# A change to a kernel

A Trainium2 kernel in raw Bass. Each change is traced through the code before it is run; then its result is given, and at the end why.

## The inputs

From the reference program:

~~~python
D_MODEL = 1024
BATCH = 1
SEQ = 256
DEPTH = 2
N_MIXERS = 2
N_ATTN_LAYERS = (DEPTH + 1) // 2
N_SSM_LAYERS = DEPTH // 2
HEAD_DIM = 64
N_HEADS = D_MODEL // (2 * HEAD_DIM)
Q_BLOCK = 128
REL_BUCKETS = 32
REL_MAX_DIST = 128
GROUP_CH = 16
GROUPS = D_MODEL // GROUP_CH
SSM_STATE = 64
SSM_CHUNK = 128
D_FF = 2816
FFN_RESIDUAL = 0.5
PLE_DIM = 256
N_NORMS = 8
RMS_EPS = 1e-6
NEG_INF = -1e30
DEPTH_2 = 1
N_Q_HEADS = 8
N_KV_HEADS = 2
WINDOW = 128
ATT_BLOCK = 128
N_BUCKETS = 32
MAX_DISTANCE = 128
REC_HEADS = 4
REC_KEY_DIM = 128
REC_VAL_DIM = 128
REC_CHUNK = 64
EPS = 1e-6
ATT_Q_W = N_Q_HEADS * HEAD_DIM
ATT_KV_W = N_KV_HEADS * HEAD_DIM
REC_K_W = REC_HEADS * REC_KEY_DIM
REC_V_W = REC_HEADS * REC_VAL_DIM
IN_W = ATT_Q_W + 2 * ATT_KV_W + 2 * REC_K_W + 2 * REC_V_W + 2 * D_MODEL
_drawn_inputs = setup_inputs
def setup_inputs(seed=0):
    out = dict(first_inputs(seed))
    for name, value in second_inputs(seed + 1).items():
        if name != "x":
            out[name + "_2"] = value
    return out
def setup_inputs(seed=0):
    import zlib
    import numpy as np
    out = dict(_drawn_inputs(seed))
    spreads = {}
    factors = {'ssm_lam_re': 64.0,
     'ssm_b_re': 2.856,
     'ssm_b_im': 2.865,
     'ssm_c_re': 2.846,
     'ssm_c_im': 2.875,
     'ssm_b_glu': 8.0,
     'rel_bias_2': 3.139,
     'norm_ffn1_2': 6.564,
     'norm_mix_2': 4.636,
     'attn_sinks_2': 64.0,
     'rec_norm_2': 34.198,
     'norm_ffn2_2': 6.859,
     'norm_ple_2': 64.0,
     'w_ple_gate_2': 2.921}
    for name, (base, spread) in spreads.items():
        noise = np.random.default_rng([zlib.crc32(name.encode()), seed]).standard_normal(out[name].shape)
        drawn = base * np.exp(spread * noise) if base else spread * noise
        out[name] = __import__('jax').numpy.asarray(drawn.astype(out[name].dtype))
    for name, factor in factors.items():
        out[name] = (out[name] * factor).astype(out[name].dtype)
    return out
~~~

## The kernel

This version passes the check below. Parts that the changes do not touch are left out, as marked.

~~~python
import math
from contextlib import ExitStack
import numpy as np
import concourse.bass as bass
from concourse import mybir
D = 1024
S = 256
FF = 2816
NF = FF // 128
U = 2048
HU = U // 2
NRAW = 2
# ... lines 13 to 23 left out
ATTN_AT, PLE_AT, GLU_AT, MIX_AT = 66, (164, 322, 518), 240, 398
N_HALF = 528
N_SET = 13
POST = (1, 2, 3, 4, 5, 6, 7, 8)
GATED = (4, 6, 8, 12)
DEFER = (1,)
GATES = (3, 7, 11)
HELD = (0,)
STARTS = (0, 2, 4, 6, 8, 10)
FOLDED = STARTS + GATES
PLACED, STORED = 5, 12
ROW_G1 = {1: 0, 2: 2, 3: 3, 4: 4, 5: 5, 6: 9, 7: 10, 8: 11}
ROW_G2 = {1: 1, 5: 6, 9: 12, 12: 13}
ROW_GLU = (7, 8)
COL_G = 9
N_COLS = COL_G + 72
# ... lines 40 to 46 left out
LO, HI = slice(0, 512), slice(512, D)
# ... lines 48 to 53 left out
LAST.update(v0=ATTN_AT + 3, v2=ATTN_AT + 17, v3=ATTN_AT + 23, wo=ATTN_AT + 31, glu1=GLU_AT + 11, glu2=GLU_AT + 15, w_out=MIX_AT + 53)
LAST.update({f"proj{i}": PLE_AT[i] + 1 for i in range(3)})
LAST.update({f"gate{i}": PLE_AT[i] + 9 for i in range(3)})
QK_AT = [(4 if h < 6 else 6) + 2 * h for h in range(8)]
# ... lines 58 to 76 left out
def counts(per):
    base = [0]
    for n in per:
        base.append(base[-1] + 2 * n)
    return lambda k, h, i=None: base[k] + h * per[k] + (per[k] if i is None else i + 1)
N_SQ1 = [2 * (k in POST) for k in range(N_SET)]
# ... lines 83 to 90 stand in the diff
n_x = counts([0] + [2] * 12)
n_r1 = counts([int(k in POST) for k in range(N_SET)])
n_two = counts([0 if k in FOLDED else 2 for k in range(N_SET)])
n_one = counts([1] * N_SET)
n_tr = counts([1 if k == PLACED else 0 if k == STORED else 2 for k in range(N_SET)])
n_part = counts([2 * (k in GATED) for k in range(N_SET)])
n_ev = counts([0 if k in (PLACED, STORED) else 2 for k in range(N_SET)])
# ... lines 98 to 100 left out
    def wait_ge(self, s, n):
        if self.seen.get(id(s), 0) < n:
            self.seen[id(s)] = n
            self.e.wait_ge(s, n)
class Weave:
# ... lines 106 to 118 left out
    def finish(self, task):
# ... lines 120 to 130 left out
def program(nc, w, rows, cols, pT, b1c, ssm_s, ssm_b, ssm_c, ssm_cc, oh, idn, eo, x, out, scr):
    f32, f32r, i32 = mybir.dt.float32, mybir.dt.float32r, mybir.dt.int32
    ALU, ACT, AX = mybir.AluOpType, mybir.ActivationFunctionType, mybir.AxisListType
    MUL, ADD, SUB, MAX, BYP = ALU.mult, ALU.add, ALU.subtract, ALU.max, ALU.bypass
    ctx = ExitStack()
    with ctx:
        def sb(name, shape, dt=f32):
            return ctx.enter_context(nc.sbuf_tensor(name, shape, dt))
        def sem(name):
            return ctx.enter_context(nc.semaphore(name))
# ... lines 141 to 143 left out
        X = sb("X", [128, 2, D])
        xn = sb("xn", [128, 2, D])
# ... lines 146 to 157 left out
        idt = sb("idt", [128, 128])
# ... lines 159 to 163 left out
        SC = sb("SC", [128, SW])
        PS = ctx.enter_context(nc.psum_tensor("PS", [128, 8, 512], f32))
# ... lines 166 to 179 left out
        def in128(a):
            return a.rearrange("p (b t) -> p b t", t=128)
        def turned(a):
            return in128(a)[:, :, ::-1]
# ... lines 184 to 188 left out
        s_raw = [sem(f"s_raw{i}") for i in range(NRAW)]
        s_first, s_hi0, s_lo0 = (sem(n) for n in ("s_first", "s_hi0", "s_lo0"))
        s_row = [sem(f"s_row{i}") for i in range(2)]
        l_x = [sem(f"l_x{i}") for i in range(2)]
        s_nil = sem("s_nil")
        l_id, l_b1, l_ct, l_snk, l_lam, l_eo = (sem("l_" + n) for n in ("id", "b1", "ct", "snk", "lam", "eo"))
        l_pr = sem("l_pr")
        l_tab = [sem(f"l_tab{k}") for k in range(2)]
        l_big = [sem(f"l_big{k}") for k in range(2)]
        s_scr = sem("s_scr")
        l_par = sem("l_par")
        l_bc = sem("l_bc")
        l_ca = sem("l_ca")
        s_out = sem("s_out")
        s_hi, s_lo, s_used, s_y, s_half = (sem(n) for n in ("s_hi", "s_lo", "s_used", "s_y", "s_half"))
        s_gu, s_silu, s_hm, s_hT, s_hhi, s_hlo = (sem(n) for n in ("s_gu", "s_silu", "s_hm", "s_hT", "s_hhi", "s_hlo"))
        s_sq, s_yg, s_ms, s_r1, s_X, s_r2, s_xn = (sem(n) for n in ("s_sq", "s_yg", "s_ms", "s_r1", "s_X", "s_r2", "s_xn"))
# ... lines 206 to 211 stand in the diff
            ("sc", "add", "max", "exp", "rc", "at", "pt", "aT", "av", "sq", "r", "on", "xt", "oh", "ol"))
        s_turn, s_rho, s_e1, s_rot, s_dec, s_sc, s_c0, s_k0, s_kt, s_wT, s_xr, m_gg, m_av2, m_sf = (
            sem(n) for n in ("s_turn", "s_rho", "s_e1", "s_rot", "s_dec", "s_sc", "s_c0", "s_k0", "s_kt", "s_wT", "s_xr", "m_gg", "m_av2", "m_sf"))
        s_vc, s_gc, s_sin, s_zc, s_zk, s_sp, s_kp, s_kb, s_wt, s_wl, s_cst = (
            sem(n) for n in ("s_vc", "s_gc", "s_sin", "s_zc", "s_zk", "s_sp", "s_kp", "s_kb", "s_wt", "s_wl", "s_cst"))
        s_perm, s_u, s_tg, s_in, s_st, s_ys, s_gelu, s_ghi, s_glo, s_z1, s_z2 = (
            sem(n) for n in ("s_perm", "s_u", "s_tg", "s_in", "s_st", "s_ys", "s_gelu", "s_ghi", "s_glo",
                             "s_z1", "s_z2"))
        m_lb, m_lexp, m_aT, m_zero, m_f, m_q, m_aq, m_ak, m_av, m_ii, m_rg, m_sg = (
            sem(n) for n in ("m_lb", "m_lexp", "m_aT", "m_zero", "m_f", "m_q", "m_aq", "m_ak", "m_av", "m_ii", "m_rg", "m_sg"))
        m_fs, m_sc, m_pq, m_kb, m_p, m_pp, m_tr, m_kT, m_s, m_S = (
            sem(n) for n in ("m_fs", "m_sc", "m_pq", "m_kb", "m_p", "m_pp", "m_tr", "m_kT", "m_s", "m_S"))
        m_x, m_ex, m_kd = (sem(n) for n in ("m_x", "m_ex", "m_kd"))
        w_mx, w_nm, w_dn, w_p = (sem(n) for n in ("w_mx", "w_nm", "w_dn", "w_p"))
        m_at, m_o, m_osq, m_or, m_on, m_ot, m_rec, m_rhi, m_rlo, m_gm, m_mg, m_phi, m_plo = (
            sem(n) for n in ("m_at", "m_o", "m_osq", "m_or", "m_on", "m_ot", "m_rec", "m_rhi", "m_rlo", "m_gm", "m_mg",
# ... lines 228 to 232 left out
        ms1, r1, ms2, r2 = ([[stat() for _ in range(2)] for _ in range(N_SET)] for _ in range(4))
        W_OF = [1.0] * N_SET
# ... lines 235 to 246 left out
        def tr_bank(k, h, kq):
            if k == 2:
                return ((0, 1), (6, 7))[h][kq]
            if k == 6:
                return ((2, 3), (6, 7))[h][kq]
            return ((0, 1), (2, 3))[h][kq] if k in (3, 7, 11) else ((4, 5), (6, 7))[h][kq]
# ... lines 253 to 258 left out
        big = [SC[:, 0:nh * 384].rearrange("p (h k) -> p h k", h=nh) for nh in b_nh]
        cut = Cut(16 * 384)
        q_t = cut(8 * S).rearrange("p (h t) -> p h t", h=8)
        k_t = cut(8 * S).rearrange("p (h t) -> p h t", h=8)
        vv = cut(2 * D).rearrange("p (h n) -> p h n", h=2)
# ... lines 264 to 269 stand in the diff
        o_place += [(phi[:, h, :], plo[:, h, :]) for h in range(2)]
        o_place += [(xhi[:, h, :], xlo[:, h, :]) for h in range(2)]
        a_s = [dict(sums=stat(4), nmx=stat(4), rc=stat(4), rl=stat(2), ss=stat(2), ms=stat(2), r=stat(2)) for _ in range(8)]
        RNG = ((0, 256), (256, 384))
        def o_bank(h):
            return h % 2
        def head_at(j, lag):
            return [SCORE_AT.index(j - lag)] if j - lag in SCORE_AT else []
# ... lines 278 to 364 left out
        def take_turns(k, steps, hooks={}, order=None):
            at = [0, 0]
            for i, h in enumerate(order or (ORDER_DEFER if k in DEFER else ORDER)):
                steps[at[h]](k, h)
                at[h] += 1
                if i in hooks:
                    hooks[i]()
            return at
# ... lines 373 to 375 left out
        def y_ready(q, k, h, low=False):
# ... lines 377 to 383 left out
        def sync(sp):
# ... lines 385 to 477 left out
            for h in range(2):
                for i, f in enumerate((LO, HI)):
                    q.wait_ge(s_xn, n_two(STORED, h, i))
                    sp.dma_start(out[0, 128 * h:128 * h + 128, f], xn[:, h, f]).then_inc(s_out, 16)
            sp.wait_ge(s_out, 64)
        def gpsimd(g):
            q = Waits(g)
            ms_n, own = [0], [0]
            def rstd(ms, r, ss, n, scale, eps, done):
                ms_n[0] += 1
                if n == 0:
                    g.tensor_scalar(ms, ss[:, 0:1], ss[:, 1:2], eps, ADD, ADD).then_inc(s_ms, 1)
                else:
                    g.tensor_scalar(ms, ss, scale, eps, MUL, ADD).then_inc(s_ms, 1)
# ... lines 492 to 496 left out
            def post_r(k, h):
                if k in POST:
                    if k == PLACED:
                        q.wait_ge(s_cst, 16)
                    q.wait_ge(s_sq, n_sq(k, h, N_SQ1[k] - 1))
                    rstd(ms1[k][h], r1[k][h], ss1[k][h], 0, None, 1e-6 / W_OF[k] ** 2, s_r1)
            def norm_r(k, h):
# ... lines 504 to 510 stand in the diff
                        norm_r(k, h)
                    return
                take_turns(k, (none, none, post_r, norm_r, none, none, none))
            def link(i, done=s_gc):
                if done is s_gc:
# ... lines 516 to 519 left out
            def clear():
                q.wait_ge(s_X, n_x(2, 1))
# ... lines 522 to 598 left out
        def scalar(a):
# ... lines 600 to 624 left out
            def linear(name, kts, head=1, tail=1, finish=None, there=None, n_fill=1):
                v0 = LAST[name] - kts + 1
                for ks in groups(kts, head, tail):
                    for k in ks:
                        use(v0 + k)
                        if there:
                            there(k)
                    if finish and ks[0] == 0:
                        finish()
                    ahead.done = v0 + ks[-1]
                    bg.fill(n_fill)
            def squares(k, h, cols=(0, 1)):
                if k not in POST:
                    return
                ss, y, sc = ss1[k][h], y_of(k, h), 1 / 32 if k in GATED else 1 / (32 * W_OF[k])
                q.wait_ge(s_sq, n_sq(k, h, 0) - 1)
                for i in cols:
                    f = (LO, HI)[i]
                    if k in GATED:
                        q.wait_ge(s_gated, n_part(k, h, i))
                    else:
                        y_ready(q, k, h, i == 0)
                    q.wait_ge(s_sq, n_sq(k, h, i) - 1)
                    a.activation(wk[:, f], y[:, f], ACT.Square, scale=sc, accum_out=ss[:, i:i + 1]).then_inc(s_sq, 1)
# ... lines 649 to 661 left out
            def squares2(k, h):
                ss = ss2[k][h]
                if k == 0:
                    q.wait_ge(l_x[h], 16)
                for i, f in enumerate((LO, HI)):
                    if k:
                        q.wait_ge(s_X, n_x(k, h, i))
                    q.wait_ge(s_sq, n_sq(k, h, N_SQ1[k] + i) - 1)
                    d = xn[:, h, f] if k in FOLDED else wk[:, f]
                    a.activation(d, X[:, h, f], ACT.Square, scale=1 / 16 if k in GATES else 1 / 32, accum_out=ss[:, i:i + 1]).then_inc(s_sq, 1)
            def evict_hi(k, h, kqs=(0, 1)):
                if k in (PLACED, STORED):
                    return
                for kq in kqs:
                    q.wait_ge(s_tr, n_tr(k, h, kq))
                    p = PS[:, tr_bank(k, h, kq), :].rearrange("p (k t) -> p k t", k=4)
                    a.activation(xhi[:, 4 * kq:4 * kq + 4, 128 * h:128 * h + 128], p, ACT.Copy).then_inc(s_xhi, 1)
            def none(k, h):
                pass
            steps = (none, squares, none, squares2, none, evict_hi, none)
            def settle(k, hooks={}):
                take_turns(k, steps, hooks)
# ... lines 684 to 763 left out
            def released(n):
                ahead.done = down_at(n, NF - 3)
                use(down_at(n, NF - 1))
                ahead.done = down_at(n, NF - 1)
            def ple_start(layer):
                q.wait_ge(l_pr, 16 * layer + 16)
                a.activation(phi[:, 0:2, :], pr_t, ACT.Copy).then_inc(s_phi, 1)
            def ple(layer):
                k = (3, 7, 11)[layer]
                v0 = LAST[f"proj{layer}"] - 1
                def projected(h):
                    if h:
                        q.wait_ge(s_used, LAST[f"proj{layer}"] + 1)
                    else:
                        q.wait_ge(s_y, LINEARS.index(f"proj{layer}") + 1)
                    a.activation(prj[:, h, :], flat(4 + 2 * h), ACT.Copy).then_inc(s_prj, 1)
# ... lines 780 to 791 left out
            def exponential(h):
                pr, sc = prs[h % 2], scs[h % 2]
# ... lines 794 to 797 left out
                for m in range(2):
                    for c, (l, z) in enumerate(RNG):
                        e = a.activation(pr[:, m, l:z], sc[:, m, l:z], ACT.Exp, bias=n4[:, m, c:c + 1], accum_out=s4[:, m, c:c + 1])
                e.then_inc(a_exp, 1)
            def turned_weights(h):
# ... lines 803 to 805 left out
                a.activation(turned(aTs[h % 2]), in128(PS[:, o_bank(h), 0:384]), ACT.Copy).then_inc(a_aT, 1)
# ... lines 807 to 810 left out
                    e = a.activation(at[:, 128 * c:128 * c + 128], PS[:, o_bank(h), 128 * c:128 * c + 128], ACT.Square,
                                     accum_out=a_s[h]["ss"][:, c:c + 1])
                e.then_inc(a_sq, 1)
# ... lines 814 to 844 stand in the diff
                    if j == 18:
                        values("v2", 2, slice(0, 256), slice(512, 768))
# ... lines 847 to 849 left out
                    half_unit(ATTN_AT + j)
# ... lines 851 to 853 left out
                for j in (30, 31):
                    use(ATTN_AT + j)
                ahead.done = ATTN_AT + 31
            def turns_():
# ... lines 858 to 862 left out
                a.activation(z_ar, z_den, ACT.Sin, scale=TWO_PI).then_inc(s_sin, 1)
# ... lines 864 to 880 left out
            def tables():
# ... lines 882 to 894 left out
                for i in range(0, 32, 2):
                    q.wait_ge(s_wT, i // 2 + 1)
                    a.activation(wl[:, i:i + 2, :, :], PS[:, 7, :].rearrange("p (i k n) -> p i k n", i=2, k=2), ACT.Copy).then_inc(s_wl, 1)
# ... lines 898 to 923 left out
            def mixers():
# ... lines 925 to 1038 left out
                q.wait_ge(s_used, v0[0] + 1)
                a.activation(ak, PS[:, 4 + n % 2, 0:S], ACT.Copy).then_inc(m_ak, 1)
                n += 1
                half_unit(v0[0] + 1, 0)
                q.wait_ge(s_used, v0[0] + 2)
                a.activation(avc, PS[:, 4 + n % 2, 0:S], ACT.Copy).then_inc(m_av, 1)
# ... lines 1045 to 1047 left out
                for c in range(4):
                    half_unit(v0[0], 2)
                    v0[0] += 1
                    if c == 1:
                        q.wait_ge(m_tr, 1)
                        a.activation(av, PS[:, 5, S:2 * S].rearrange("p (h n) -> p h n", h=2), ACT.Copy).then_inc(m_av, 1)
                q.wait_ge(s_used, v0[0])
                for h in range(2):
                    a.activation(ii[:, h, :], PS[:, h, :], ACT.Copy).then_inc(m_ii, 1)
                bg.add(states())
                for j in range(8):
                    while j < 2 and "d" not in done:
                        bg.fill()
                    if j in (4, 6):
                        q.wait_ge(s_used, pair())
                        a.activation(sgr[:, j - 4:j - 2, :], two(4 + n % 2), ACT.Tanh, scale=0.5).then_inc(m_rg, 1)
# ... lines 1064 to 1067 left out
                    q.wait_ge(s_used, pair())
# ... lines 1069 to 1071 left out
                    a.activation(sgm[j], two(4 + n % 2), ACT.Tanh, scale=0.5).then_inc(m_sg, 1)
# ... lines 1073 to 1076 left out
                bg.finish(outputs)
                a.activation(xhi[:, 2:4, :], gg[:, 2:4, :], ACT.Copy, scale=ct[:, 8:9]).then_inc(m_rhi, 1)
                for i in range(8):
# ... lines 1080 to 1083 left out
                    for j in (2 * i - 6, 2 * i - 5) if 3 <= i < 6 else ():
                        q.wait_ge(m_mg, j + 1)
                        a.activation(m_place[j][0], sgm[j][:, 0, :], ACT.Copy, scale=0.5).then_inc(m_phi, 1)
                q.wait_ge(s_used, v0[0])
                for j in (6, 7):
                    q.wait_ge(m_mg, j + 1)
                    a.activation(m_place[j][0], sgm[j][:, 0, :], ACT.Copy, scale=0.5).then_inc(m_phi, 1)
# ... lines 1091 to 1097 stand in the diff
            ffn(1)
            bg.drain()
            ple(0)
# ... lines 1101 to 1104 left out
            settle(5)
# ... lines 1106 to 1120 left out
        def vector(v):
# ... lines 1122 to 1147 left out
            def linear(name, kts, head=1, tail=1, finish=None, there=None, n_fill=1):
                v0 = LAST[name] - kts + 1
                for ks in groups(kts, head, tail):
                    for k in ks:
                        use(v0 + k)
                        if there:
                            there(k)
                    if finish and ks[0] == 0:
                        finish()
                    ahead.done = v0 + ks[-1]
                    bg.fill(n_fill)
# ... lines 1159 to 1164 left out
            def row_in(i):
                q.wait_ge(s_row[i % 2], 16 * (i // 2 + 1))
                return gr[:, i % 2, :]
            def gated(k, h, i):
# ... lines 1169 to 1175 left out
                v.scalar_tensor_tensor(y_of(k, h)[:, f], gate_of(k, h)[:, f], 1.0, z, ADD, MUL).then_inc(s_gated, 1)
            def yg_of(k, h):
                return y_of(k, h) if in_banks(k, h) else xn[:, h, :]
            def gated_times_g(k, h):
                y, g1 = y_of(k, h), row_in(ROW_G1[k])
                for i, f in enumerate((LO, HI)):
# ... lines 1182 to 1184 left out
                    v.tensor_tensor(yg_of(k, h)[:, f], y[:, f], g1[:, f], MUL).then_inc(s_yg, 1)
            def gate_or_low(k, h):
                if k in POST:
                    y, g1 = y_of(k, h), row_in(ROW_G1[k])
                    if k == PLACED:
                        q.wait_ge(s_cst, 16)
                    q.wait_ge(s_sq, n_sq(k, h, 0))
                    v.tensor_tensor(y[:, LO], y[:, LO], g1[:, LO], MUL).then_inc(s_yg, 1)
            def times_g(k, h):
                if k not in POST:
                    return
                y, g1 = y_of(k, h), row_in(ROW_G1[k])
                q.wait_ge(s_sq, n_sq(k, h, 1))
                v.tensor_tensor(y[:, HI], y[:, HI], g1[:, HI], MUL).then_inc(s_yg, 1)
            def add_x(k, h):
                if k == 0:
                    return
                if k == 1:
                    q.wait_ge(l_x[h], 16)
                else:
                    q.wait_ge(s_X, n_x(k - 1, h))
                if k in POST:
                    q.wait_ge(s_r1, n_r1(k, h))
                    q.wait_ge(s_yg, n_yg(k, h))
                    src, by = yg_of(k, h), r1[k][h]
                else:
                    src, by = y_of(k, h), W_OF[k]
                for i, f in enumerate((LO, HI)):
                    if k == STORED:
                        q.wait_ge(s_gated, n_part(k, h, i))
# ... lines 1215 to 1220 stand in the diff
                if k in (9, 10, 11):
                    q.wait_ge(s_tr, n_tr(k - 1, h))
                for f in (LO, HI):
                    v.scalar_tensor_tensor(xn[:, h, f], X[:, h, f], r2[k][h], g2[:, f], MUL, MUL).then_inc(s_xn, 1)
            def place_u(k, h):
                if k != PLACED:
                    return
                b = (4, 6)[h]
                q.wait_ge(s_tr, n_tr(k, h))
                for m in range(2):
                    v.transpose(xn[:, h, 512 * m:512 * m + 512], PS[:, b + m, :]).then_inc(s_u, 1)
            def evict_lo(k, h, kqs=(0, 1)):
                if k in (PLACED, STORED):
                    return
                for kq in kqs:
                    q.wait_ge(s_xhi, n_ev(k, h, kq))
                    p = PS[:, tr_bank(k, h, kq), :].rearrange("p (k t) -> p k t", k=4)
                    f = (slice(None), slice(4 * kq, 4 * kq + 4), slice(128 * h, 128 * h + 128))
                    v.tensor_tensor(xlo[f], p, xhi[f].bitcast(f32), SUB).then_inc(s_xlo, 1)
            def none(k, h):
                pass
            steps = (gate_or_low, times_g, add_x, none, norm, place_u, evict_lo)
# ... lines 1243 to 1328 left out
            def released(n):
                ahead.done = down_at(n, NF - 3)
                use(down_at(n, NF - 1))
                ahead.done = down_at(n, NF - 1)
# ... lines 1333 to 1359 left out
            def biased(h):
                sc = scs[h % 2]
                n4 = a_s[h]["nmx"].rearrange("p (m c) -> p m c", m=2)
                q.wait_ge(a_sc, h + 1)
# ... lines 1364 to 1370 stand in the diff
            def weighted(h):
                s, pr, at = a_s[h], prs[h % 2], ats[h % 2]
# ... lines 1373 to 1378 left out
                for c, (l, z) in enumerate(RNG):
# ... lines 1380 to 1382 left out
                for c, (l, z) in enumerate(RNG):
# ... lines 1384 to 1386 left out
            def head_normed(h):
# ... lines 1388 to 1390 left out
                for c in range(2):
                    e = v.scalar_tensor_tensor(xn[:, c, vc], PS[:, o_bank(h), 128 * c:128 * c + 128], s["r"][:, c:c + 1], g8, MUL, MUL)
                e.then_inc(a_on, 1)
            def head_lo(h):
# ... lines 1395 to 1402 stand in the diff
                        weighted(h)
                    for h in head_at(j, 7):
                        head_lo(h)
                    for h in head_at(j, 1):
                        biased(h)
                q.wait_ge(l_b1, 16)
# ... lines 1409 to 1414 stand in the diff
                        q.wait_ge(l_lam, 16)
                        v.tensor_tensor(lp[:, 0:64], lv[:, 0:64], lv[:, 64:128], MUL).then_inc(s_lam, 1)
                        v.tensor_tensor(lp[:, 64:128], lv[:, 128:192], lv[:, 192:256], MUL).then_inc(s_lam, 1)
                        q.wait_ge(s_lam, 2)
                        v.tensor_reduce(lam[:, 0:2], lp.rearrange("p (a b) -> p a b", a=2), AX.X, ADD).then_inc(s_lam, 1)
                    if j == 8:
# ... lines 1421 to 1423 left out
                        v.tensor_scalar(lam[:, 3:4], lam[:, 2:3], 0.2, None, ADD).then_inc(s_lam, 1)
                for j in (30, 31):
                    use(ATTN_AT + j)
                ahead.done = ATTN_AT + 31
# ... lines 1428 to 1545 left out
            def s5():
                q.wait_ge(s_rot, 1)
                def low(m, gs=(0, 1)):
# ... lines 1549 to 1603 left out
            def mixers():
# ... lines 1605 to 1779 left out
                for j in range(2):
                    pair()
                    for h in (2 * j, 2 * j + 1):
# ... lines 1783 to 1786 left out
                        v.tensor_scalar(kq[:, h, :], fq[:, h, :], -1.0, 1.0, MUL, ADD).then_inc(m_f, 1)
# ... lines 1788 to 1815 left out
                for i in range(8):
# ... lines 1817 to 1824 left out
                    for j in () if m else (j0, j0 + 1):
                        q.wait_ge(s_used, v0[0])
                        q.wait_ge(m_sg, j + 1)
                        v.scalar_tensor_tensor(sgm[j], sgm[j], 1.0, two(j), ADD, MUL).then_inc(m_gm, 1)
                    for j in () if m else (j0, j0 + 1):
                        q.wait_ge(m_gm, j + 1)
                        v.tensor_tensor(sgm[j][:, 0, :], sgm[j][:, 0, :], sgm[j][:, 1, :], ADD).then_inc(m_mg, 1)
# ... lines 1832 to 1834 left out
                linear("w_out", 8, tail=2)
            v.memset(nil, 0.0).then_inc(s_nil, 1)
            start(0)
# ... lines 1838 to 1844 stand in the diff
            ffn(1)
            bg.drain()
# ... lines 1847 to 1852 left out
            v.tensor_copy(perm.rearrange("p (s n) -> p s n", s=T), idt.rearrange("p (n s) -> p s n", s=T)).then_inc(s_perm, 1)
            take_turns(5, steps, order=ORDER_SUM)
# ... lines 1855 to 1873 left out
        def tensor(pe):
# ... lines 1875 to 1886 left out
            def run(parts, base, last, by_half=None, finish=None, step=2, between=None):
                for h in range(2):
# ... lines 1889 to 1906 left out
                    for low in (False, True) if by_half is not None and not h else (None,):
# ... lines 1908 to 1911 left out
                        for u, ahi, alo, first, end in parts:
# ... lines 1913 to 1920 left out
                            if h:
                                e.then_inc(s_used, 1)
            def linear(name, acts, base=0, head=1, tail=1, by_half=None, finish=None, ready=None, n_fill=1, step=2, between=None, after=None):
                kts = len(acts)
                v0 = LAST[name] - kts + 1
                for ks in groups(kts, head, tail):
                    parts = []
                    for k in ks:
                        if len(ks) == 1:
                            weight(v0 + k)
                        parts.append((v0 + k, *acts[k], k == 0, k == kts - 1))
                        if ready:
                            ready(k)
                    first = by_half is not None and ks[0] == 0
                    run(parts, base, ks[-1] == kts - 1, by_half if first else None, finish if first else None, step, None if ks[0] else between)
                    if first:
                        q.wait_ge(s_xlo, n_ev(by_half, 1))
                    bg.fill(n_fill)
                    if after:
                        after(ks[-1])
            def half_unit(u, o):
# ... lines 1942 to 1946 left out
                e.then_inc(s_used, 1)
            def first_half_unit(u, o, settled):
# ... lines 1949 to 1956 left out
                e.then_inc(s_used, 1)
            x_acts = [(xhi[:, k, :], xlo[:, k, :]) for k in range(8)]
            p_acts = [(phi[:, k, :], plo[:, k, :]) for k in range(2)]
            def fill_in(b, u, n):
                hi, _ = weight(u)
                for _ in range(n):
                    mm(PS[:, b, :], hi[:, 0:128], hi[:, 0:512], True, True)
            def turn_idle(k, b, s, n, products=4):
                q.wait_ge(s, n)
# ... lines 1966 to 1972 stand in the diff
                    return
                if k in POST:
# ... lines 1975 to 1987 stand in the diff
                    q.wait_ge(s_xn, n_two(k, h))
                    q.wait_ge(s_perm, 1)
                    b = (4, 6)[h]
                    for m in range(2):
                        e = mm(PS[:, b + m, :], perm, xn[:, h, 512 * m:512 * m + 512], True, True)
                    e.then_inc(s_tr, 1)
# ... lines 1994 to 1996 left out
                src = X if k in FOLDED else xn
                for kq in range(2):
                    if k == 0:
                        q.wait_ge(l_x[h], 16)
                    elif k in FOLDED:
                        q.wait_ge(s_X, n_x(k, h, kq))
                    else:
                        q.wait_ge(s_xn, n_two(k, h, kq))
# ... lines 2005 to 2007 left out
                    e.then_inc(s_tr, 1)
            def none(k, h):
                pass
            steps = (none, none, none, none, none, transposed, none)
            def settle(k, hooks={}):
                take_turns(k, steps, hooks)
# ... lines 2014 to 2022 left out
            def ffn(n):
# ... lines 2024 to 2076 left out
                def held_parts():
                    fs = (NF - 3, NF - 2, NF - 1)
                    def products(f, h, c, low=None):
                        u, i = down_at(n, f), f % 4
                        hi, lo = weight(u)
                        cols = slice(512 * c, 512 * c + 512)
# ... lines 2083 to 2101 left out
                    e.then_inc(s_used, 1)
# ... lines 2103 to 2105 left out
                    for f in fs[1:]:
                        products(f, 1, 1).then_inc(s_used, 1)
# ... lines 2108 to 2125 left out
            def ple(layer):
# ... lines 2127 to 2129 left out
                for i in range(2):
# ... lines 2131 to 2133 left out
                    for h in range(2):
# ... lines 2135 to 2137 left out
                        for c in range(2):
# ... lines 2139 to 2141 left out
                            if h and c:
                                e.then_inc(s_used, 1)
# ... lines 2144 to 2146 left out
                linear(f"gate{layer}", x_acts, 4, head=2, tail=2, by_half=k,
                       between=lambda: q.wait_ge(s_prj, 2 * layer + 2))
            def bias_tiles(k):
                for _ in range(6):
                    yield
                q.wait_ge(s_xlo, n_ev((0, 8)[k], 1))
                q.wait_ge(l_tab[k], 32)
                mm(PS[0:b_nh[k], 7, 0:384], b_tab[0:32, 0:b_nh[k]], b_oh[0:32, :], True, True).then_inc(s_bt, 1)
# ... lines 2155 to 2160 stand in the diff
                    ql, kl = q_t[64 * m:64 * m + 64, h, :], k_t[64 * m:64 * m + 64, h, :]
                    mm(PS[:, 6 + m, 0:256], ql[:, 128:256], kl[:, :], True, True)
                    e = mm(PS[:, 6 + m, 256:384], ql[:, 0:128], kl[:, 0:128], True, True)
                e.then_inc(a_sc, 1)
            def weights_turned(h):
                at = ats[h % 2]
                q.wait_ge(a_at, h + 1)
                q.wait_ge(s_vv, 2)
                if h >= 2:
                    q.wait_ge(a_ol, h - 1)
                for c in range(3):
                    e = pe.transpose(PS[:, o_bank(h), 128 * c:128 * c + 128], at[:, 128 * c:128 * c + 128], idt[:, :])
                e.then_inc(a_pt, 1)
            def times_v(h):
                bo, aTi, vc = o_bank(h), aTs[h % 2], slice(128 * h, 128 * h + 128)
                q.wait_ge(a_aT, h + 1)
                q.wait_ge(s_vv, (2, 2, 4, 6)[h // 2])
                mm(PS[:, bo, 128:256], aTi[:, 0:128], vv[:, 0, vc], True, False)
                mm(PS[:, bo, 128:256], aTi[:, 128:256], vv[:, 1, vc], False, True)
                mm(PS[:, bo, 0:128], aTi[:, 256:384], vv[:, 0, vc], True, True).then_inc(a_av, 1)
            def head_turned(h):
                q.wait_ge(a_on, h + 1)
                for c in range(2):
                    e = pe.transpose(PS[:, o_bank(h), 128 * c:128 * c + 128], xn[:, c, 128 * h:128 * h + 128], idt[:, :])
                e.then_inc(a_xt, 1)
            def attention():
                def values(name, cols, bank, ns, last, by_half=None):
                    w_n = cols.stop - cols.start
                    per = HU // w_n
                    for h in range(2):
                        for low, n in [(b, n) for m in (ns[:2], ns[2:]) for b in (False, True) for n in m] if by_half is not None and not h else [(None, n) for n in ns]:
                            if low is not True and by_half is not None:
# ... lines 2193 to 2200 stand in the diff
                            for k in range(per):
                                kt = per * n + k
                                l_hi, l_lo = (a[:, 128 * h:128 * h + 128] for a in x_acts[kt])
                                for i, (l, r) in enumerate(((l_hi, hi), (l_hi, lo), (l_lo, hi))):
                                    if low is None or low == (i == 2):
                                        e = mm(PS[:, bank + h, cols], l, r[:, k, :], kt + i == 0, kt == 7 and i == 2)
                            if low is False:
                                continue
                            if h:
                                e.then_inc(s_used, 1)
                            elif last and n == ns[-1]:
                                e.then_inc(s_y, 1)
                def heads(j):
                    for h in head_at(j, 4):
                        times_v(h)
                    for h in head_at(j, 0):
                        scores(h)
                    for h in head_at(j, 6):
                        head_turned(h)
# ... lines 2220 to 2225 stand in the diff
                            values("v2", slice(0, 256), 2, (n,), n == 1)
                            heads(16 + n)
# ... lines 2228 to 2233 stand in the diff
                for n in range(2):
# ... lines 2235 to 2240 stand in the diff
                for _ in range(11):
                    yield
                q.wait_ge(s_sp, 4)
# ... lines 2244 to 2629 left out
def pack(i):
# ... lines 2631 to 2671 left out
    head = lambda h: aq[:, 64 * h:64 * h + 64]
# ... lines 2673 to 2698 left out
def layout(i):
# ... lines 2700 to 2706 left out
    cols = np.zeros((128, N_COLS), np.float32)
# ... lines 2708 to 2755 left out
~~~

## The check

Each version is built for the chip and then run in the instruction-level simulator with its race detector on. The run must end, and the outputs must be finite and agree with the reference within bounds. A version can fail by a data race, a semaphore race, a deadlock, NaN or inf, wrong values, a read of memory that it has not written, or a refusal by the build. The simulator fills memory that was never written with NaN and refuses most reads of bytes that still belong to an earlier tile.

## Change 1, to the kernel above

~~~diff
--- before.py
+++ after.py
@@ -83,8 +83,6 @@
 n_sq_first = counts([n + 2 for n in N_SQ1])
 def n_sq(k, h, i=None):
     n = N_SQ1[k]
-    if k in DEFER:
-        return n_sq_first(k, h, i)
     i = n + 1 if i is None else i
     return n_sq_first(k, 0, 0) + (h * n + i if i < n else n + 2 * h + i)
 n_yg = counts(N_SQ1)
@@ -206,6 +204,7 @@
         s_tr, s_xhi, s_xlo, s_mh = (sem(n) for n in ("s_tr", "s_xhi", "s_xlo", "s_mh"))
         s_bt, s_vec = sem("s_bt"), sem("s_vec")
         s_phi, s_plo, s_prj, s_gate, s_gated = (sem(n) for n in ("s_phi", "s_plo", "s_prj", "s_gate", "s_gated"))
+        a_rk, a_rkT, a_key = (sem(n) for n in ("a_rk", "a_rkT", "a_key"))
         s_g8, s_vv, s_lam, s_lexp, s_qk = (sem(n) for n in ("s_g8", "s_vv", "s_lam", "s_lexp", "s_qk"))
         a_sc, a_add, a_max, a_exp, a_rc, a_at, a_pt, a_aT, a_av, a_sq, a_r, a_on, a_xt, a_oh, a_ol = (
             sem("a_" + n) for n in
@@ -264,6 +263,7 @@
         scs, prs = ([cut(768).rearrange("p (m n) -> p m n", m=2) for _ in range(2)] for _ in range(2))
         ats, aTs = ([cut(384) for _ in range(2)] for _ in range(2))
         g8 = b1t[:, 128:256]
+        rk = xn[:, :, 896:1024]
         lam, le = stat(4), stat(2)
         lv, lp = prs[1][:, 0, 0:256], prs[1][:, 1, 0:128]
         o_place = [(hhi[:, h, :], hlo[:, h, :]) for h in range(4)]
@@ -504,7 +504,7 @@
                 q.wait_ge(s_sq, n_sq(k, h))
                 rstd(ms2[k][h], r2[k][h], ss2[k][h], 0, None, 4e-6 if k in GATES else 1e-6, s_r2)
             def settle(k):
-                if k in FOLDED or k == STORED:
+                if k in FOLDED + DEFER or k == STORED:
                     for h in range(2):
                         post_r(k, h)
                     for h in range(2):
@@ -814,31 +814,35 @@
             def head_hi(h):
                 q.wait_ge(a_xt, h + 1)
                 a.activation(o_place[h][0], PS[:, o_bank(h), 0:S], ACT.Copy).then_inc(a_oh, 1)
-            def query_key(h):
+            def query(h):
                 b = 4 + h % 2
                 q.wait_ge(s_used, ATTN_AT + QK_AT[h] + 2)
-                a.activation(turned(q_t[:, h, :]), in128(PS[:, b, 0:S]), ACT.Copy, scale=0.125)
-                a.activation(k_t[:, h, :], PS[:, b, S:2 * S], ACT.Copy).then_inc(s_qk, 1)
+                a.activation(turned(q_t[:, h, :]), in128(PS[:, b, 0:S]), ACT.Copy, scale=0.125).then_inc(s_qk, 1)
             def values(name, bank, cols, out):
                 for h in range(2):
                     if h:
                         q.wait_ge(s_used, LAST[name] + 1)
                     else:
                         q.wait_ge(s_y, LINEARS.index(name) + 1)
-                    a.activation(vv[:, h, out], PS[:, bank + h, cols], ACT.Copy).then_inc(s_vv, 1)
+                    q.wait_ge(s_r2, n_one(1, h))
+                    a.activation(vv[:, h, out], PS[:, bank + h, cols], ACT.Copy, scale=r2[1][h]).then_inc(s_vv, 1)
             def attention():
                 def heads(j):
                     for h in head_at(j, 4):
                         turned_weights(h)
                     for h in head_at(j, 0):
-                        query_key(h)
+                        query(h)
                     for h in head_at(j, 7):
                         head_hi(h)
                     for h in head_at(j, 5):
                         head_squares(h)
                     for h in head_at(j, 2):
                         exponential(h)
-                linear("v0", 4, head=4, tail=0, finish=lambda: evict_hi(1, 1))
+                def turned_1():
+                    evict_hi(1, 1)
+                    squares2(1, 0)
+                    squares2(1, 1)
+                linear("v0", 4, head=4, tail=0, finish=turned_1)
                 use(ATTN_AT + 4)
                 values("v0", 0, slice(0, 512), slice(0, 512))
                 for j in range(4, 30):
@@ -1091,7 +1095,12 @@
                 linear("w_out", 8, tail=2)
             start(0)
             ffn(0)
-            settle(1, {1: lambda: released(0)})
+            squares(1, 0)
+            released(0)
+            squares(1, 1, (0,))
+            evict_hi(1, 0, (0,))
+            squares(1, 1, (1,))
+            evict_hi(1, 0, (1,))
             attention()
             start(1)
             bg.add(inputs_())
@@ -1215,6 +1224,15 @@
                     elif k not in POST:
                         y_ready(q, k, h, i == 0)
                     v.scalar_tensor_tensor(X[:, h, f], src[:, f], by, X[:, h, f], MUL, ADD).then_inc(s_X, 1)
+            def add_x_times_g2(k, h):
+                q.wait_ge(l_x[h], 16)
+                q.wait_ge(s_r1, n_r1(k, h))
+                q.wait_ge(s_yg, n_yg(k, h))
+                g2 = row_in(ROW_G2[k])
+                for i, f in enumerate((LO, HI)):
+                    v.scalar_tensor_tensor(X[:, h, f], yg_of(k, h)[:, f], r1[k][h], X[:, h, f], MUL, ADD).then_inc(s_X, 1)
+                    q.wait_ge(s_X, n_x(k, h, i))
+                    v.tensor_tensor(xn[:, h, f], X[:, h, f], g2[:, f], MUL).then_inc(s_xn, 1)
             def norm(k, h):
                 g2 = row_in(ROW_G2[k])
                 q.wait_ge(s_r2, n_one(k, h))
@@ -1364,7 +1382,9 @@
                 q.wait_ge(l_big[0], 16 * BIAS_LOADS[0])
                 if h >= 2:
                     q.wait_ge(a_exp, h - 1)
-                v.tensor_tensor(sc, PS[:, 6:8, 0:384], big[0][:, 2 * h:2 * h + 2, :], ADD).then_inc(a_add, 1)
+                for c, (l, z) in enumerate(RNG):
+                    e = v.scalar_tensor_tensor(sc[:, :, l:z], PS[:, 6:8, l:z], r2[1][1 - c], big[0][:, 2 * h:2 * h + 2, l:z], MUL, ADD)
+                e.then_inc(a_add, 1)
                 q.wait_ge(a_add, h + 1)
                 for c, (l, z) in enumerate(RNG):
                     v.tensor_reduce(n4[:, :, c:c + 1], sc[:, :, l:z], AX.X, MAX, negate=True).then_inc(a_max, 1)
@@ -1395,8 +1415,23 @@
                 hi, lo = o_place[h]
                 q.wait_ge(a_oh, h + 1)
                 v.tensor_tensor(lo, PS[:, o_bank(h), 0:S], hi.bitcast(f32), SUB).then_inc(a_ol, 1)
+            def factors():
+                q.wait_ge(s_tr, n_tr(1, 1))
+                for h in range(2):
+                    q.wait_ge(s_r2, n_one(1, h))
+                    v.tensor_scalar(xn[:, h, 768:896], idt[:, :], 0.0, r2[1][h], MUL, ADD).then_inc(a_rk, 1)
+            def key(h):
+                if h == 0:
+                    q.wait_ge(a_rkT, 1)
+                    v.tensor_copy(rk, PS[:, 2, 0:S].rearrange("p (h t) -> p h t", h=2)).then_inc(a_rk, 1)
+                    q.wait_ge(a_rk, 3)
+                q.wait_ge(s_used, ATTN_AT + QK_AT[h] + 2)
+                k2, p2 = (a.rearrange("p (h t) -> p h t", h=2) for a in (k_t[:, h, :], PS[:, 4 + h % 2, S:2 * S]))
+                v.tensor_tensor(k2, p2, rk, MUL).then_inc(a_key, 1)
             def attention():
                 def heads(j):
+                    for h in head_at(j, 0):
+                        key(h)
                     for h in head_at(j, 6):
                         head_normed(h)
                     for h in head_at(j, 3):
@@ -1409,6 +1444,8 @@
                 v.tensor_scalar(g8, b1t[:, 0:128], 0.8, None, MUL).then_inc(s_g8, 1)
                 linear("v0", 4, head=4, tail=0, finish=lambda: evict_lo(1, 1))
                 for j in range(4, 30):
+                    if j == 5:
+                        factors()
                     heads(j)
                     half_unit(ATTN_AT + j)
                     if j == 6:
@@ -1838,7 +1875,15 @@
             bg.add(bias_tiles(0))
             ffn(0)
             bg.drain()
-            take_turns(1, steps, {2: lambda: released(0)})
+            gate_or_low(1, 0)
+            times_g(1, 0)
+            add_x_times_g2(1, 0)
+            released(0)
+            gate_or_low(1, 1)
+            evict_lo(1, 0, (0,))
+            times_g(1, 1)
+            add_x_times_g2(1, 1)
+            evict_lo(1, 0, (1,))
             attention()
             start(1)
             bg.add(inputs_())
@@ -1966,7 +2011,7 @@
                 fill_in(b, LAST[BEFORE[k]] + 1, products)
             def meanwhile(k, h):
                 b = tr_bank(k, h, 0)
-                if h and k not in DEFER:
+                if h:
                     if k == PLACED:
                         return
                     fill_in(b, LAST[BEFORE[k]] + 1, 4)
@@ -1975,13 +2020,12 @@
                     turn_idle(k, b, s_sq, n_sq(k, h, 0))
                     turn_idle(k, b, s_r1, n_r1(k, h))
                 turn_idle(k, b, s_X, n_x(k, h, 1), 9 if k == PLACED else 4)
-                if k not in DEFER:
-                    turn_idle(k, b, s_X, n_x(k, 1, 1), 8 if k == PLACED else 4)
+                turn_idle(k, b, s_X, n_x(k, 1, 1), 8 if k == PLACED else 4)
             def transposed(k, h):
                 if k == STORED:
                     return
                 q.wait_ge(l_id, 16)
-                if k not in FOLDED and not (h and k in DEFER):
+                if k not in FOLDED + DEFER:
                     meanwhile(k, h)
                 if k == PLACED:
                     q.wait_ge(s_wl, 16)
@@ -2155,6 +2199,7 @@
                 yield
             def scores(h):
                 q.wait_ge(s_qk, h + 1)
+                q.wait_ge(a_key, h + 1)
                 if h:
                     q.wait_ge(a_add, h)
                 for m in range(2):
@@ -2193,8 +2238,7 @@
                                 q.wait_ge(s_xhi, n_ev(by_half, h, n // 2))
                             if low is not False and by_half is not None:
                                 q.wait_ge(s_xlo, n_ev(by_half, h, n // 2))
-                            if low is False and h == 0 and n == 2:
-                                fill_in(tr_bank(1, 1, 0), ATTN_AT, 4)
+                            if low and h == 0 and n == 2:
                                 transposed(1, 1)
                             u = LAST[name] - 8 // per + 1 + n
                             hi, lo = (a.rearrange("p (k n) -> p k n", k=per) for a in weight(u))
@@ -2220,6 +2264,10 @@
                     for h in head_at(j, 3):
                         weights_turned(h)
                 values("v0", slice(0, 512), 0, range(4), True, 1)
+                q.wait_ge(a_rk, 2)
+                for h in range(2):
+                    e = pe.transpose(PS[:, 2, 128 * h:128 * h + 128], xn[:, h, 768:896], idt[:, :])
+                e.then_inc(a_rkT, 1)
                 for h in range(8):
                     if h == 6:
                         for n in range(2):
@@ -2228,6 +2276,7 @@
                     b = 4 + h % 2
                     if h >= 2:
                         q.wait_ge(s_qk, h - 1)
+                        q.wait_ge(a_key, h - 1)
                     for n in range(2):
                         half_unit(ATTN_AT + QK_AT[h] + n, PS[:, b, S * n:S * n + S])
                         heads(QK_AT[h] + n)
@@ -2235,6 +2284,7 @@
                     values("v3", slice(256, 512), 2, (n,), n == 1)
                     heads(22 + n)
                 q.wait_ge(s_qk, 8)
+                q.wait_ge(a_key, 8)
                 linear("wo", o_place, 4, tail=2, step=-2, ready=lambda k: q.wait_ge(a_ol, k + 1),
                        between=lambda: q.wait_ge(s_vv, 6), after=lambda k: heads(24 + k))
             def tables():
~~~

### Trace

1. The hunks, in order.
- `n_sq`: the `DEFER` branch goes, so k=1 counts both halves' first squares, then both halves' second squares.
- New semaphores `a_rk`, `a_rkT`, `a_key`.
- `rk = xn[:, :, 896:1024]`.
- GpSimd `settle`: k=1 takes the post_r, post_r, norm_r, norm_r path.
- Scalar: `query` evicts only q. `values` scales by `r2[1][h]`. `squares2(1, ...)` moves into `turned_1`. The settle of k=1 is written out by hand.
- Vector: `add_x_times_g2`, with no r2 in xn. `biased` multiplies scores by `r2[1][1 - c]`. `factors` and `key` are new, and the settle is written out.
- Tensor: `meanwhile` loses its `DEFER` cases, and `transposed` now skips `meanwhile` for both halves of k=1. `scores` waits on `a_key`. `transposed(1, 1)` moves before the low products of n=2. Two transposes go into bank 2, and waits on `a_key` are added.

2. Square counts. For k=1, `N_SQ1` is 2. With B increments before this layer, `n_sq(1,0,0)` = B+1, (0,1) = B+2, (1,0) = B+3, (1,1) = B+4. For squares2, `n + 2 * h + i` gives B+5, B+6 for h=0 and B+7, B+8 for h=1. Scalar issues `squares(1, 0)`, LO and HI of h=1, then `squares2(1, 0)` and `squares2(1, 1)`: eight in that order. The `q.wait_ge(s_sq, n_sq(...) - 1)` lines match. GpSimd's two rstd pairs wait on B+2, B+4, B+6, B+8. Closed.

3. Can the hand-written settle block? Vector's h=0 part needs both squares of h=0 and r1 of h=0, which need nothing of h=1. Its `s_xn` feeds `transposed(1, 0)`, then scalar's `evict_hi(1, 0, (0,))`. Vector's `gate_or_low(1, 1)` needs B+3, which scalar issues before that evict. Vector's `times_g(1, 1)` needs B+4, which follows it. `evict_lo(1, 0, (0,))` waits on a scalar evict that needs only h=0's transpose. No cycle in the printed lines.

4. PE order in `values` for v0, h=0: high n=0,1, low n=0,1, high n=2,3, then low n=2,3. High n=2 needs `s_xhi` for (0, kq 1). Low n=2 needs `s_xlo` for it, which vector gives after `add_x_times_g2(1, 1)`. `transposed(1, 1)` needs only `s_xn` of h=1 and writes `tr_bank` (6,7), while the sums are in bank 0. Then `turned_1` evicts it and squares X. `squares2` writes `wk`, since 1 is not in `FOLDED`, so xn stays intact for the transpose. Closed.

5. Who writes `rk` before it is read? `factors` waits `s_tr` for `n_tr(1, 1)`, so PE has finished reading xn, and waits `s_r2` for each half. It writes `idt*0 + r2` to `xn[:, h, 768:896]`: every column is r2 by token. PE waits `a_rk` 2 and transposes into `PS[:, 2, 128h:...]`, giving r2 along the free axis on every partition. `key(0)` waits `a_rkT` 1, copies to `rk`, and waits `a_rk` 3. The key multiply is by token column: correct. Head 6 later overwrites columns 768:896, after `a_rkT`; head 7 overwrites `rk` only after its scores, which wait on `a_key` 8.

6. Bank 2 reuse. v2 enters bank 2 at h==6. By then PE has waited `a_key` 4 at h=5, so `key(0)` has read bank 2. Closed.

7. Does the `a_key` chain close? `QK_AT[0]` is 4. `key(0)` waits for units 4 and 5, which vector has already split if the score trip is 6; `SCORE_AT` is left out. PE's h=2 waits `a_key` 1, h=7 waits 6, and the final wait is 8. Eight increments exist. No cycle is visible.

8. Do Scalar and Vector meet in one bank? `query(h)` reads `PS[:, b, 0:S]` and `key(h)` reads `PS[:, b, S:2 * S]`, b = 4 + h%2. Both wait on the same `s_used` value and nothing orders one against the other. The Trainium skill's PSUM page says that two engines on one bank and quadrant at once collide, reads against reads included. These are disjoint reads, so no data dependence is violated. Whether the race detector treats read against read as a conflict is not shown. This is a real hardware hazard and a possible fault, but not one certain in the check.

9. Value scaling. `vv[:, h, out]` has tokens of half h on partitions, and `scale=r2[1][h]` is a [P,1] operand by token. Correct: a value is linear in its token's r2.

10. Query scaling. In `scores`, columns 0:256 come from `ql[:, 128:256]`, the second query block, and 256:384 from block 0. `RNG` c=0 is (0,256) and uses `r2[1][1]`; c=1 uses `r2[1][0]`. The block is right. Is the partition right as well?
`query` writes `turned(q_t[:, h, :])` from `in128(PS[:, b, 0:S])`, and `turned` is `in128(a)[:, :, ::-1]`. So q_t column p of a block holds query 127-p. As the stationary operand it puts query 127-p on score partition p. `turned_weights` confirms it: after the weights are transposed, it writes `turned(aTs[h % 2])`, putting the queries back in natural order before `times_v`.

11. In which order is r2? `squares2` accumulates over `X[:, h, f]`, so `ss2` and `r2[1][h]` hold token p on partition p. X's rows are natural: `l_x` loads them and `out[0, 128 * h:128 * h + 128, f]` stores them from tiles of the same layout. `biased` then multiplies the score row of query 127-p by the r2 of token p. First row: query 127 gets token 0's factor. Row 63: query 64 gets token 63's. Last row: query 0 gets token 127's. None is its own.

12. Could this cancel? Softmax over keys does not remove a per-row factor on the logits before the bias is added; it acts as a temperature. Earlier, r2 was inside xn through `norm`, thus in q before the reversal. Nothing printed reverses r2: `factors` turns only the key side. The factors of two tokens differ by the spread of their RMS, probably a few percent, so each row's weights are off in both maps. Their difference is normalised and carried through every later layer. The kernel keeps hi and lo parts of its activations, which suggests tight bounds, though the bounds are not given.

13. Legality of new operands. `scalar_tensor_tensor` in `biased` has one PSUM tensor and one SBUF tensor; `key` likewise. `factors` uses an immediate and a pointer scalar. VectorE may read these. Closed.

14. Weighing. The reversed query rows against natural-order r2 happen on every schedule and give finite wrong numbers. The unordered reads of bank 4 or 5 by Scalar and Vector come earlier in the run but count only if the checker flags read against read. A pass would need the RMS spread to fall within the bounds. The forecast is wrong values.

Verdict before the run: it gives wrong values (chance of passing: 15 in 100).

### Result

The version failed with a data race.

~~~text
PsumBankConflict: PSUM bank conflict (core 0): DVE READ(PS) and the earlier Activation READ(PS) both use PSUM bank 4, partitions 0-31, and nothing orders them: the earlier instruction is Activation instruction #177 and engine DVE is only synchronized with Activation instructions through #176.
Prior Instruction I-1483 : ACT Activation wait:S[s_used]>=72 out=[dt.float32@SC_set+6271:[[21248, 128], [128, 2], [-1, 128]]] in=[dt.float32@PS_set+2048:[[4096, 128], [1, 256]], 0, 0.125, 0] func=ActivationFunctionType.Copy  update:S[s_qk]++1
Current Instruction I-4231 : DVE TensorTensor wait:S[s_used]>=72 out=[dt.float32@SC_set+8192:[[21248, 128], [1, 256]]] in=[dt.float32@PS_set+2304:[[4096, 128], [1, 256]], dt.float32@xn_set+896:[[2048, 128], [1024, 2], [1, 128]]] op=AluOpType.mult  update:S[a_key]++1
~~~

## Trying a fix

Step 8 found this: `query(0)`, ACT #177, and `key(0)` read bank 4 after the same `s_used` 72; DVE knows ACT only through #176. `key` needs `s_qk` at `h + 1`. Steps 10 and 11 also hold, so `biased` needs r2 reversed.

~~~diff
--- before.py
+++ after.py
@@ -1383,6 +1383,7 @@
                 if h >= 2:
                     q.wait_ge(a_exp, h - 1)
+                q.wait_ge(a_rk, 7)
                 for c, (l, z) in enumerate(RNG):
-                    e = v.scalar_tensor_tensor(sc[:, :, l:z], PS[:, 6:8, l:z], r2[1][1 - c], big[0][:, 2 * h:2 * h + 2, l:z], MUL, ADD)
+                    e = v.scalar_tensor_tensor(sc[:, :, l:z], PS[:, 6:8, l:z], r1[1][1 - c], big[0][:, 2 * h:2 * h + 2, l:z], MUL, ADD)
                 e.then_inc(a_add, 1)
                 q.wait_ge(a_add, h + 1)
@@ -1426,5 +1427,11 @@
                     v.tensor_copy(rk, PS[:, 2, 0:S].rearrange("p (h t) -> p h t", h=2)).then_inc(a_rk, 1)
                     q.wait_ge(a_rk, 3)
+                    for c in range(2):
+                        v.tensor_tensor(xn[:, c:c + 1, 768:896], rk[:, c:c + 1, :], turned(idt[:, :]), MUL).then_inc(a_rk, 1)
+                    q.wait_ge(a_rk, 5)
+                    for c in range(2):
+                        v.tensor_reduce(r1[1][c], xn[:, c, 768:896], AX.X, ADD).then_inc(a_rk, 1)
                 q.wait_ge(s_used, ATTN_AT + QK_AT[h] + 2)
+                q.wait_ge(s_qk, h + 1)
                 k2, p2 = (a.rearrange("p (h t) -> p h t", h=2) for a in (k_t[:, h, :], PS[:, 4 + h % 2, S:2 * S]))
                 v.tensor_tensor(k2, p2, rk, MUL).then_inc(a_key, 1)
~~~

The `s_qk` wait orders every bank 4 and 5 read pair, and Scalar's `query(h)` needs nothing from `key(h)`. Masking `rk` with the reversed identity and summing puts token 127-p's factor on partition p. `r1[1]` is free after `add_x_times_g2`; the scratch was already transposed by PE. Counts reach 7 on `a_rk`. Risks are the reversed operand, the reduce's shape, and a conflict in a left-out part that the first race hid. Chance of passing: 73 in 100.

The patched version passed the check.

The run confirms that the added `s_qk` wait clears the reported pair, though the patched version was not run on a chip. The wait adds only the order needed: within each head, Vector's read of the bank now follows Scalar's. The change keeps its aim. That step 11's order alone would have failed is not proven, nor is the `r1[1]` hunk by itself. That `r1[1]` is free rests partly on left-out lines.

## Why change 1 failed

The deciding rule is in the Trainium skill's PSUM page: no two engines may access one bank and quadrant at once, reads against reads and disjoint columns included. PE's waits on both `s_qk` and `a_key` protect its own later writes, but do not order the two readers. Before change 1, Scalar's `query_key` made both reads on one queue.

A chip would be at risk too: the page measures Scalar-read against Vector-read in one bank as raising `PSUM_COLLISION`, mostly with wrong data. This kernel was not run on a chip.

The trace in hindsight. Step 8 found the exact pair, then set it aside: "Whether the race detector treats read against read as a conflict is not shown." The page that step cited counts reads against reads, and the printed code shows equal `s_used` waits for all eight heads. "These are disjoint reads, so no data dependence is violated" answered a question about bytes, while the rule goes by bank and quadrant. Step 14 then ranked this unordered pair below a fault in the values.

The order of the factors in steps 10 and 11 stands by the code: `r2[1][1 - c]` is in natural token order while the score rows are reversed. The patched version multiplies `rk` by the reversed identity and sums each row, so that partition p of `r1[1][c]` holds the factor of token 127-p. The "few percent" in step 12 was a guess.

To carry over. When a change splits the eviction of one PSUM bank between ScalarE and VectorE, look for an order between the two engines, direct or through a third, wherever they touch the same bank and quadrant, even if both only read disjoint columns. A shared wait on the producer's semaphore does not order them.
